# A change to a kernel

A Trainium2 kernel in Tile. Each change is traced through the code before it is run; then its result is given, and at the end why.

## The inputs

From the reference program:

~~~python
D_MODEL = 1024
BATCH = 1
SEQ = 512
DEPTH = 2
GRID_W = 64
CTX_LEN = 256
QBLOCK = 128
ROPE_THETA = 10000.0
NORM_EPS = 1e-6
NEG_INF = -1e30
DIFF_HEADS = 4
DIFF_QK_DIM = 32
DIFF_V_DIM = 64
SWA_Q_HEADS = 4
SWA_KV_HEADS = 2
SWA_HEAD_DIM = 64
WINDOW = 128
MLA_HEADS = 4
MLA_Q_RANK = 192
MLA_KV_RANK = 128
MLA_NOPE_DIM = 64
MLA_ROPE_DIM = 32
MLA_V_DIM = 64
GQA_Q_HEADS = 4
GQA_KV_HEADS = 2
GQA_HEAD_DIM = 64
FFN_DIM = 2816
CONV_WIDTH = 3
N_MOD = 6
DIFF_COLS = 4 * DIFF_HEADS * DIFF_QK_DIM + DIFF_HEADS * DIFF_V_DIM
SWA_COLS = (SWA_Q_HEADS + 2 * SWA_KV_HEADS) * SWA_HEAD_DIM
MLA_COLS = MLA_Q_RANK + MLA_KV_RANK + MLA_ROPE_DIM
GQA_COLS = (GQA_Q_HEADS + 2 * GQA_KV_HEADS) * GQA_HEAD_DIM
IN_COLS = DIFF_COLS + SWA_COLS + MLA_COLS + GQA_COLS
MIX_WIDTH = (DIFF_HEADS * DIFF_V_DIM + SWA_Q_HEADS * SWA_HEAD_DIM
             + MLA_HEADS * MLA_V_DIM + GQA_Q_HEADS * GQA_HEAD_DIM)
kernel_name = "hybrid_head_group_diffusion_trunk"
def setup_inputs(seed: int = 0) -> dict:
    key = jax.random.key(seed)
    keys = iter(jax.random.split(key, 32))
    L, D = DEPTH, D_MODEL
    def normal(shape, scale):
        return jax.random.normal(next(keys), shape, jnp.float32) * scale
    def gain(shape):
        return 1.0 + normal(shape, 0.05)
    return {
        "x": normal((BATCH, SEQ, D), 1.0),
        "c": normal((BATCH, D), 1.0),
        "ctx": normal((BATCH, CTX_LEN, D), 1.0),
        "c_ctx": normal((D,), 1.0),
        "w_mod": normal((L, D, N_MOD * D), 0.5 * D ** -0.5),
        "b_mod": normal((L, N_MOD * D), 0.01),
        "g_mix_pre": gain((L, D)),
        "g_mix_post": gain((L, D)),
        "g_ffn_pre": gain((L, D)),
        "g_ffn_post": gain((L, D)),
        "w_in": normal((L, D, IN_COLS), D ** -0.5),
        "diff_lam_q1": normal((L, DIFF_QK_DIM), 0.1),
        "diff_lam_k1": normal((L, DIFF_QK_DIM), 0.1),
        "diff_lam_q2": normal((L, DIFF_QK_DIM), 0.1),
        "diff_lam_k2": normal((L, DIFF_QK_DIM), 0.1),
        "diff_g_sub": gain((L, DIFF_V_DIM)),
        "swa_sink": normal((L, SWA_Q_HEADS), 1.0),
        "mla_g_q": gain((L, MLA_Q_RANK)),
        "mla_g_kv": gain((L, MLA_KV_RANK)),
        "mla_w_uq": normal((L, MLA_Q_RANK, MLA_HEADS * (MLA_NOPE_DIM + MLA_ROPE_DIM)), MLA_Q_RANK ** -0.5),
        "mla_w_ukv": normal((L, MLA_KV_RANK, MLA_HEADS * (MLA_NOPE_DIM + MLA_V_DIM)), MLA_KV_RANK ** -0.5),
        "gqa_g_q": gain((L, GQA_HEAD_DIM)),
        "gqa_g_k": gain((L, GQA_HEAD_DIM)),
        "w_out": normal((L, MIX_WIDTH, D), MIX_WIDTH ** -0.5),
        "ffn_w_up": normal((L, D, 2 * FFN_DIM), D ** -0.5),
        "ffn_conv_w": normal((L, CONV_WIDTH, 2 * FFN_DIM), CONV_WIDTH ** -0.5),
        "ffn_conv_b": normal((L, 2 * FFN_DIM), 0.01),
        "ffn_w_down": normal((L, FFN_DIM, D), FFN_DIM ** -0.5),
    }
def setup_inputs(seed=0):
    import zlib
    import numpy as np
    out = dict(_drawn_inputs(seed))
    spreads = {}
    factors = {'g_mix_pre': 2.896,
     'g_ffn_post': 2.824,
     'diff_lam_k1': 3.392,
     'diff_lam_q2': 6.309,
     'diff_lam_k2': 8.0,
     'diff_g_sub': 13.042,
     'swa_sink': 64.0,
     'mla_g_q': 8.0,
     'mla_g_kv': 6.954,
     'gqa_g_q': 8.0,
     'gqa_g_k': 8.0,
     'ffn_conv_b': 8.0}
    for name, (base, spread) in spreads.items():
        noise = np.random.default_rng([zlib.crc32(name.encode()), seed]).standard_normal(out[name].shape)
        drawn = base * np.exp(spread * noise) if base else spread * noise
        out[name] = jnp.asarray(drawn.astype(out[name].dtype))
    for name, factor in factors.items():
        out[name] = (out[name] * factor).astype(out[name].dtype)
    return out
~~~

## The kernel

This version passes the check below. Parts that the changes do not touch are left out, as marked.

~~~python
import math
from contextlib import ExitStack
import numpy as np
import concourse.bacc as bacc
import concourse.bass as bass
import concourse.tile as tile
from concourse import mybir
from concourse.bass_utils import run_bass_kernel_spmd
F32 = mybir.dt.float32
F32R = mybir.dt.float32r
AF = mybir.ActivationFunctionType
ALU = mybir.AluOpType
AX = mybir.AxisListType
PSUM = bass.MemoryType.PSUM
DRAM = bass.MemoryType.DRAM
P = 128
D = 1024
KD = D // P
# ... lines 19 to 25 stand in the diff
EPS = 1e-6
NEG = -1e30
def _rot_rows(nheads, dim, half):
    n = dim // 4
    return [(h, a, half, i) for h in range(nheads) for a in range(2) for i in range(n)]
# ... lines 31 to 33 left out
    for half in range(2):
# ... lines 35 to 53 left out
    kr = _rot_cols(o2 + 320, (0,), 32)
# ... lines 55 to 59 left out
DQ0, DK0, DQ1, DK1, SQ0, SQ1, SK, GQ0, GQ1, GK, ML0, ML1, ML2 = range(13)
# ... lines 61 to 73 left out
PC_LAYER = {}
# ... lines 75 to 94 left out
    rope = np.ascontiguousarray(np.stack([c64, s64, c32, s32], 1))
# ... lines 96 to 101 left out
    mask = np.ascontiguousarray(m[:, 1:6]).reshape(P, 5 * P)
# ... lines 103 to 108 left out
def host_arrays(inp):
# ... lines 110 to 114 left out
    tiles, (vd, vs) = _in_cols()
# ... lines 116 to 132 left out
    a["wup"] = _ktiles(f["ffn_w_up"].reshape(L, D, 2 * NF, P).transpose(0, 2, 1, 3))
# ... lines 134 to 140 left out
    for l in range(L):
# ... lines 142 to 152 left out
        mq = np.ones((P, 2), np.float32)
# ... lines 154 to 164 left out
def _rot_cols_mla():
    out = []
    for half in range(2):
        for h in range(4):
            for ax in range(2):
                for i in range(8):
                    out.append(h * 96 + ax * 16 + half * 8 + i)
# ... lines 172 to 189 stand in the diff
        self.dump = dump or {}
        self.ps = {}
    def pcc(self, l, name, j=0, n=1):
        o, _ = PC_LAYER[name]
        return self.pc[l][:, o + j:o + j + n]
    def split(self, src, hi, lo, eng):
        self.nc.scalar.activation(out=hi, in_=src, func=AF.Copy)
        eng.tensor_tensor(out=lo, in0=src, in1=hi.bitcast(F32), op=ALU.subtract)
    def weights(self, src, cols, pool=None, tags=("wh", "wl"), bufs=2, eng=None, raw="wr"):
        nc = self.nc
        raw = (self.wp if raw == "wr" else pool).tile([P, 1024], F32, tag=raw, bufs=2, name="wr")
        self.gate = nc.sync.dma_start(out=raw[:, :cols], in_=src)
        hi = (pool or self.wp).tile([P, 1024], F32R, tag=tags[0], bufs=bufs, name="wh")
        lo = (pool or self.wp).tile([P, 1024], F32R, tag=tags[1], bufs=bufs, name="wl")
        self.split(raw[:, :cols], hi[:, :cols], lo[:, :cols], eng or nc.gpsimd)
        return hi, lo
    def mm3(self, ps, lh, ll, rh, rl, first, last):
        mm = self.nc.tensor.matmul
        mm(ps, lh, rh, start=first, stop=False)
# ... lines 209 to 215 stand in the diff
    def wide(self, name, tag="A"):
        p, n = self.ps[tag]
        return p.tile([P, 1024], F32, tag=tag, bufs=n, name=name)
    def rsqrt(self, ss, n, inv):
        nc = self.nc
        v, y, w = (self.sp.tile([P, 12], F32, tag=t, bufs=2, name=t)[:, :n] for t in ("rs_v", "rs_y", "rs_w"))
# ... lines 222 to 225 left out
        for _ in range(3):
# ... lines 227 to 234 left out
        ps = self.bank(tag)
# ... lines 236 to 238 left out
    def run(self):
        tc, nc, I = self.tc, self.nc, self.I
        with ExitStack() as st:
            cp = st.enter_context(tc.tile_pool(name="const", bufs=1))
# ... lines 243 to 245 left out
            self.tail = []
            self.wp = st.enter_context(tc.tile_pool(name="wp", bufs=2))
            self.hp = st.enter_context(tc.tile_pool(name="hp", bufs=2))
            self.sp = st.enter_context(tc.tile_pool(name="small", bufs=2))
# ... lines 250 to 271 stand in the diff
                    h, up = self.wout(l, tiles, ma, s2.enter_context(tc.tile_pool(name=f"wo{l}", bufs=1, reuse_waits="tile")))
            with tc.tile_pool(name=f"ffn{l}", bufs=1, reuse_waits="tile") as fp:
                return self.ffn_main(l, tiles, fp, h, up)
    def start(self, ma, fp):
        nc, I, cp = self.nc, self.I, self.cp
        self.mods = [cp.tile([P, 6, KD, 2], F32, name=f"mods{l}") for l in range(L)]
# ... lines 278 to 282 left out
        ct = cp.tile([P, KD, 2], F32, name="ct")
# ... lines 284 to 301 left out
        sc = self.sp.tile([P, KD, 2], F32, tag="sc0", bufs=1, name="sc0")
# ... lines 303 to 375 left out
        nc, I, cp = self.nc, self.I, self.cp
# ... lines 377 to 409 left out
        cb = [fp.tile([P, D], F32, name=f"cb{v}") for v in range(2)]
# ... lines 411 to 414 left out
    def mod_steps(self, fp, l, chunks, cb, bufs=2, vs=(0, 1), pool=lambda f, v: False):
        nc = self.nc
        out = []
        def one(ch, f, v, raw, last):
            m = self.mods[l][:, ch, f, v:v + 1]
            if pool(f, v):
                nc.gpsimd.tensor_tensor(out=raw, in0=raw, in1=cb[v], op=ALU.mult)
                nc.scalar.activation(out=raw, in_=raw, func=AF.Copy, accum_out=m)
            else:
                j = raw if last else fp.tile([P, D], mybir.dt.bfloat16, tag="junk", bufs=1, name="junk")
                nc.vector.scalar_tensor_tensor(out=j, in0=raw, scalar=1.0, in1=cb[v], op0=ALU.mult, op1=ALU.mult, accum_out=m)
        def step(ch, f, vv):
            def go():
                raw = fp.tile([P, D], F32, tag="wm", bufs=bufs, name="wm")
                nc.sync.dma_start(out=raw, in_=self.I["wmod"][l, ch, f])
                for v in vv:
                    one(ch, f, v, raw, v == vv[-1])
                m = self.mods[l][:, ch, f, 0:len(vv)]
                nc.vector.tensor_tensor(out=m, in0=m, in1=self.pcc(l, "bm", ch * KD + f).to_broadcast([P, len(vv)]), op=ALU.add)
            return go
        for ch in chunks:
            for f in range(KD):
                out.append(step(ch, f, vs if not isinstance(vs, dict) else vs[ch]))
        return out
# ... lines 439 to 443 left out
    def gates(self, l, kind, t, cg, pool, bufs):
        nc = self.nc
        v = t >= 4
        if v not in cg:
            c = self.sp.tile([P, KD], F32, tag="gate", bufs=2, name="gate")
            nc.vector.tensor_tensor(out=c, in0=self.mods[l][:, 2 if kind == "mix" else 5, :, int(v)],
                                    in1=self.pcc(l, "gmo" if kind == "mix" else "gfo", 0, KD), op=ALU.mult)
            dg = pool.tile([P, D], F32, tag="dgs", bufs=1, name="dgs").rearrange("p (k f) -> p k f", k=KD)
            nc.gpsimd.tensor_tensor(out=dg, in0=self.ident.unsqueeze(1).to_broadcast([P, KD, P]),
                                    in1=c.unsqueeze(2).to_broadcast([P, KD, P]), op=ALU.mult)
            cg[v] = pool.tile([P, D], F32, tag="cg", bufs=bufs, name="cg")
            for i in range(2):
                ps = self.bank("tr")
                nc.tensor.matmul(ps, self.onesp, dg[:, 4 * i:4 * i + 4].rearrange("p k f -> p (k f)"), start=True, stop=True)
                nc.scalar.activation(out=cg[v][:, i * 512:(i + 1) * 512], in_=ps, func=AF.Copy)
# ... lines 459 to 465 stand in the diff
            out[v] = (sc, self.mods[l][:, c0, :, v])
        return out
    def post_norm(self, y, cg, xsrc, dst, pool, eng):
        nc = self.nc
        x = pool.tile([P, D], F32, tag="xr", bufs=2, name="xr")
        nc.sync.dma_start(out=x, in_=xsrc)
        rs = self.rms(y, pool)
        nc.vector.scalar_tensor_tensor(out=dst, in0=y, scalar=rs, in1=cg, op0=ALU.mult, op1=ALU.mult)
        eng.tensor_tensor(out=dst, in0=dst, in1=x, op=ALU.add)
    def pre_norm(self, x, t, coef, h, pool):
        rs = self.rms(x, pool)
        xn = pool.tile([P, D], F32, tag="dgs", bufs=1, name="xn")
        self.nc.scalar.activation(out=xn, in_=x, func=AF.Copy, scale=rs)
        return lambda: self.by_feature(xn, t, coef, h, pool)
# ... lines 480 to 486 stand in the diff
            m = pool.tile([P, 4, P], F32, tag="m", bufs=2, name="m")
            for k in range(4):
                nc.tensor.transpose(ps[:, k * P:(k + 1) * P], x[:, (i + k) * P:(i + k + 1) * P], self.ident)
            for k in range(4):
                src, a, b = ps[:, k * P:(k + 1) * P], sc[:, i + k:i + k + 1], sh[:, i + k:i + k + 1]
# ... lines 492 to 496 left out
    def proj(self, l, m, h, n, mp, early=False, scale=1.0, sq=None):
        nc = self.nc
        hi, lo = self.early.pop(0) if early and self.early else self.weights(self.I["win"][l, m].rearrange("p k c -> p (k c)"), KD * P)
        wide = self.wide("pw") if early else None
# ... lines 501 to 512 left out
    def rope(self, p, tab, mp, rows=None):
        nc = self.nc
        ct, st = (self.ropet[:, 0], self.ropet[:, 1]) if tab == 64 else (self.ropet[:, 2], self.ropet[:, 3])
# ... lines 516 to 526 left out
    def hilo(self, p, n, mp, a=0, b=P):
        f = self.mq.tile([P, 2, T], F32R, tag="f", bufs=1, name="f")
        hi, lo = f[:, 0], f[:, 1]
# ... lines 530 to 532 left out
        return self.dp.tile([2, P, T], F32, tag="sc", bufs=16, name="sc")
    def op(self, mp):
        return mp.tile([P, 2, T], F32R, tag="op", bufs=4, name="op")
# ... lines 536 to 538 left out
        sq = self.mb.tile([P, T], F32, tag=ut, bufs=self.nb, name="sq")
# ... lines 540 to 543 left out
        rs = self.rsqrt(ss[:, :2 * nt], 2 * nt, 1.0 / 64)
# ... lines 545 to 577 left out
        vt = mp.tile([P, 6, 4, 2, 64], F32R, tag="v", bufs=2, name="vt")
# ... lines 579 to 589 left out
        hi, lo = (vt[:, t:t + 2, :, x, :].rearrange("p t h d -> p (t h) d") for x in range(2))
# ... lines 591 to 605 left out
    def rot(self, l, m, h, n, mp):
# ... lines 607 to 609 left out
        sq = fac = None
# ... lines 611 to 615 left out
        elif m == GK:
            p = self.proj(l, m, h, n, mp, sq=sq)
            rs = self.sums([(sq, P)], n, self.sel[:, 0:2], 64)
# ... lines 619 to 624 left out
        sc = self.scratch()
        nj = 4 if tab == 32 else 2
        for hl in range(2):
            for x in range(2):
                self.gate = nc.sync.dma_start(out=sc[hl].rearrange("(j x i) n -> x j i n", x=2, j=nj)[x][:, :, :n], in_=f[hl][64 * x:64 * x + 64, :n].bitcast(F32))
        yield sc, fac
    def load32(self, sc, j, n, mp, order):
        o = self.op(mp)
        for b, hl in enumerate(order):
# ... lines 634 to 653 stand in the diff
        k0, nk = keys
        full = self.wide("s")
        base = 0
        if mask is not None:
            base = S - (nk - C)
            segs = [(base, S - base, k0), (S, C, S)]
# ... lines 660 to 670 left out
        ps = full[:, base:base + nk]
        st = self.sp.tile([P, 4], F32, tag="st", bufs=8, name="st")
        mx, nm, rs, es = (st[:, i:i + 1] for i in range(4))
        if fac is None:
# ... lines 675 to 677 left out
            scale = 1.0
        else:
            scale, ns = fac
            nc.vector.tensor_reduce(out=mx, in_=ps[:, :nk], axis=AX.X, op=ALU.max)
            nc.vector.tensor_tensor(out=nm, in0=mx, in1=ns, op=ALU.mult)
        pt = self.mb.tile([P, T], F32, tag="P", bufs=self.nb, name="P")
        nc.scalar.activation(out=pt[:, :nk], in_=ps[:, :nk], func=AF.Exp, bias=nm, scale=scale, accum_out=rs)
        if sink is not None:
            nc.scalar.activation(out=es, in_=sink[0], func=AF.Exp, bias=nm, scale=1.0)
# ... lines 687 to 695 stand in the diff
            pos = {kt: i * P for i, kt in enumerate(kts)}
            ptile = []
            for j in range(2):
                qt = 2 * c + j
                m = (2 - qt + c) * P if banded and not ctxq else None
                fc = fac and fac(qt)
                a, ra = self.softmax(mp, passes[0], qt * P, keys, fc, sink, m)
                nk = keys[1]
                if len(passes) == 2:
                    b, rb = self.softmax(mp, passes[1], qt * P, keys, fc, sink, m)
                    nc.gpsimd.tensor_scalar(out=b[:, :nk], in0=b[:, :nk], scalar1=rb, scalar2=self.lam[l], op0=ALU.mult, op1=ALU.mult)
                    nc.vector.scalar_tensor_tensor(out=a[:, :nk], in0=a[:, :nk], scalar=ra, in1=b[:, :nk], op0=ALU.mult, op1=ALU.subtract)
                else:
# ... lines 709 to 715 stand in the diff
            after()
# ... lines 717 to 722 stand in the diff
        n = 0
        total = 2 * len(kts)
        for i in range(0, len(kts), 2):
            pair = kts[i:i + 2]
            w = len(pair) * 256
            tp = self.bank("tp")
# ... lines 729 to 734 left out
            for a, kt in enumerate(pair):
                vw = vt[:, kt, vh].rearrange("p x d -> p (x d)")
                for t in (ph, pl):
                    nc.tensor.matmul(po[:, :256], vw, t[:, a * 256:(a + 1) * 256], start=n == 0, stop=n == total - 1)
                    n += 1
        tmp = self.mb.tile([P, 256], F32, tag="to", bufs=1, name="to")[yrow:yrow + 64]
        dst = y[yrow:yrow + 64, c * 256:(c + 1) * 256]
# ... lines 742 to 764 stand in the diff
            for m in ms:
                if isinstance(m, int):
                    g = self.rot(l, m, h, T if m in keys else TQ, mp)
                    if m == GK:
                        next(g)
                        held.append(g)
                        continue
                    sc[m], fac[m] = next(g)
                    while held:
                        sc[GK], _ = next(held.pop())
                else:
# ... lines 776 to 781 stand in the diff
                y["d"] = self.ytile(mp)
            q = self.load32(sc[(DQ0, DQ1)[half]], hh, TQ, mp, (0, 0, 1, 1))
# ... lines 784 to 826 stand in the diff
                        rest[3 * KD - self.left]()
                        self.left -= 1
        def mask():
            raw = self.mq.tile([P, T], F32, tag="p", bufs=PP[self.l], name="mraw")
            self.mask = self.mq.tile([P, 5 * P], F32R, name="mask")
            self.nc.sync.dma_start(out=raw[:, :5 * P], in_=self.I["mask"])
            self.nc.gpsimd.tensor_copy(self.mask, raw[:, :5 * P])
        mla = {}
        ms = self.mla(l, h, TQ, mp, mla)
        def late():
            with self.tc.issue_after(self.gate.ins):
                if not l:
                    self.cb = self.cond(self.mq)
                self.late()
        def first_out():
            self.wo = [self.weights(self.I["wout"][l, k], D) for k in self.order[:2]]
# ... lines 843 to 848 stand in the diff
            if step in blocks:
# ... lines 850 to 862 stand in the diff
        for hl in range(2):
            for x in range(2):
                if rows == 64:
                    nc.sync.dma_start(out=sc[hl].rearrange("(j x i) n -> x j i n", x=2, i=16)[x][:, :, :n], in_=f[hl][64 * x:64 * x + 64, :n].bitcast(F32))
# ... lines 867 to 869 left out
    def mla(self, l, h, TQ, mp, res):
        nc, I = self.nc, self.I
# ... lines 872 to 874 left out
        sq = self.mq.tile([P, 2, T], F32, tag="f", bufs=1, name="sq")
# ... lines 876 to 879 left out
        tmp = [self.hp.tile([P, KD * S], F32R, tag="hx", name="mt") for _ in range(2)]
        kvh, kvl, cqh, cql = (tmp[0][:, i * T:(i + 1) * T] for i in range(4))
        cq = [(cqh, cql), [tmp[1][:, i * T:(i + 1) * T] for i in range(2)]]
        self.split(ckv, kvh, kvl, nc.vector)
        self.rope(c1, 32, mp, rows=64)
        kr = self.hilo(c1, T, mp, 64, P)
# ... lines 886 to 888 left out
        vt = mp.tile([P, 6, 4, 2, 64], F32R, tag="v", bufs=2, name="vt")
# ... lines 890 to 901 left out
        for pr in range(2):
# ... lines 903 to 911 left out
        qr = self.mq.tile([P, T], F32, tag="p", bufs=PP[self.l], name="qr")
# ... lines 913 to 929 left out
        sc = self.scratch()
        nc.sync.dma_start(out=sc[:, :, :n].rearrange("h p n -> p h n"), in_=f[:, :, :n].bitcast(F32))
        return sc
    def token_mm(self, ps, ah, al, bh, bl, first, last):
        mm = self.nc.tensor.matmul
        for i, (a, b) in enumerate(((ah, bh), (ah, bl), (al, bh))):
            for c in (slice(0, 512), slice(512, 1024)):
                mm(ps[:, c], a, b[:, c], start=first and i == 0, stop=last and i == 2)
    order = (0, 1, 2, 3, 6, 7, 4, 5)
    def out_operands(self, l, mp, TQ, tag, stage):
        if not self.yh or len(self.yh) == KD:
            self.yh = {}
        t = self.op(mp).rearrange("p x n -> p (x n)") if tag == "op" else mp.tile([P, 4 * T], F32R, tag="v", bufs=2, name="yv")
        for i in range(0, t.shape[1] // T, 2):
            k = self.order[len(self.yh)]
            self.yh[k] = hi, lo = [t[:, (i + x) * T:(i + x + 1) * T] for x in range(2)]
            raw = stage()
            self.nc.sync.dma_start(out=raw[:, :TQ], in_=self.ys[l][k][:, :TQ])
            self.split(raw[:, :TQ], hi[:, :TQ], lo[:, :TQ], self.nc.vector)
    def wout(self, l, tiles, ma, wop):
        nc, I = self.nc, self.I
        TQ = P * len(tiles)
        ws = dict(zip(self.order, self.wo))
        for j, k in enumerate(self.order[2:]):
# ... lines 954 to 963 stand in the diff
        pss = {}
        for i, t in enumerate(tiles):
            c = slice(t * P, (t + 1) * P)
            ts = tiles[:2] if i == 0 else tiles[i:i + 1] if i > 1 else ()
# ... lines 968 to 973 left out
            x = wop.tile([P, D], F32, tag="x1", bufs=2, name="x1")
            g = self.gates(l, "mix", t, cg, wop, 1)
            rest = [f() for f in pend]
            self.post_norm(ps, g, (self.xs if l else I["xn"])[t], x, wop, nc.vector)
            nc.sync.dma_start(out=self.xs[t], in_=x)
# ... lines 979 to 985 stand in the diff
                f()
            pend = [lambda x=x, t=t: self.pre_norm(x, t, coef[t >= 4], h, wop)]
        self.up_part(*up[0], h, s2)
        self.up_part(*up[1], h, s1)
        pend[0]()()
        self.up_part(*up[1], h, s2)
        return h, up
    def up_part(self, m, ps, w, h, *segs):
# ... lines 994 to 1005 stand in the diff
        todo = None
        pend = []
        su = ExitStack()
        self.psum(su, f"psA{l}", A=2)
        up = su.enter_context(self.tc.tile_pool(name=f"up{l}", bufs=1, reuse_waits="tile"))
        for gi, sz in enumerate(sizes):
            gt, dw = [], []
            for i in range(i, i + sz):
                uv = []
                for m in (i, NF + i):
                    if early:
                        _, ps, w = early[0]
                        self.up_part(*early.pop(0), h, (3 * P, P))
# ... lines 1019 to 1039 stand in the diff
                        if todo is None:
                            cb = self.cond(up)
                            todo = self.mod_steps(up, 0, (5,), cb) + self.mod_steps(up, 1, (1, 0), cb)
                            todo += self.mod_steps(up, 1, (2, 3, 4, 5), cb, vs=(0,))
                        for _ in range(3):
                            if todo:
                                todo.pop(0)()
            i += 1
            fin = gi == len(sizes) - 1
            if fin:
                su.close()
# ... lines 1051 to 1071 stand in the diff
                if f"xf{l}" in self.dump:
                    nc.gpsimd.dma_start(out=self.dump[f"xf{l}"][t * P:(t + 1) * P], in_=y)
                if last:
                    nc.sync.dma_start(out=self.out[t], in_=y)
                    continue
# ... lines 1077 to 1081 left out
        if not last:
            self.earlyv = self.vweights(l + 1, 0), {}
            raw = self.wp.tile([P, 1024], F32, tag="wr", bufs=2, name="vr")
            for i, t in enumerate((4, 0)):
                ps = self.wide("ve", "dn")[:, :512]
                self.vpair(ps, t, self.earlyv[0], hn)
                r = self.earlyv[1][t] = raw[:, i * 512:(i + 1) * 512]
                nc.scalar.activation(out=r, in_=ps, func=AF.Copy)
                if i == 0:
                    pend[0]()()
        su.close()
# ... lines 1093 to 1099 stand in the diff
        Prog(tc, I, out).run()
    r = run_bass_kernel_spmd(nc, [arrays], core_ids=[0])
    o = np.asarray(r.results[0]["out"])
    return o.reshape(1, S, D)
~~~

## The check

Each version is built for the chip and then run in the instruction-level simulator with its race detector on. The run must end, and the outputs must be finite and agree with the reference within bounds. A version can fail by a data race, a semaphore race, a deadlock, NaN or inf, wrong values, a read of memory that it has not written, or a refusal by the build. The simulator fills memory that was never written with NaN and refuses most reads of bytes that still belong to an earlier tile. Tile gives a tile its slot at its first write; tiles of one tag take their slots in the order in which the code first writes them, while other ready work may be reordered; a deadlock over slots is found when the kernel is built. The race detector takes semaphore waits and drains, with what follows from them, as order. Queue order serves between TensorE's matmuls and transposes, except in the row-tile case below; on another engine it does not order a compute instruction's write after an earlier compute instruction's read, whatever the distance. It also counts as data races, when nothing orders them, two engines on one PSUM bank and 32-partition quadrant, reads included; two matmuls from different row tiles of one tiling mode into one bank and quadrant; and two Pool instructions in which different Q7 cores both read or both write the same 16 partitions, the cores being counted from each operand's start partition. A wait on an engine's compute instruction covers its earlier compute instructions. Most reads of SBUF or PSUM bytes last written under another tensor's name are refused, padding included.

## Change 1, to the kernel above

~~~diff
--- before.py
+++ after.py
@@ -19,7 +19,6 @@
 S = 512
 C = 256
 T = S + C
-GAP = 2
 L = 2
 FFN = 2816
 NF = FFN // P
@@ -172,18 +171,18 @@
     return out
 I32 = mybir.dt.int32
 PB, PP = (5, 5), (3, 3)
-ORDER = ("DQ0 DK0 late +4 Vd DQ1 SK d0 mask DK1 +3 SQ0 d1 +1 GK Vs +23 d2 s0 d3 GQ1 SQ1 GQ0 +1 s1 s2 g0 mla g1 "
-         "s3 g2 +8 g3 mla +7 mla l0 l1 l2 out l3 +1",
+ORDER = ("DQ0 DK0 late +4 Vd DQ1 SK d0 mask DK1 +3 SQ0 d1 +1 GK Vs +6 GQ0 SQ1 d2 cs0 cs1 GQ1 cs2 cs3 d3 +4 mla cg0 cg1 "
+         "cg2 +4 mla cg3 +2 mla cl0 cl1 cl2 cl3 ctx s0 s1 s2 s3 g0 g1 g2 g3 l0 l1 l2 l3 rest out",
          "DQ0 Vd DK0 DK1 GQ0 mask Vs DQ1 SQ1 d0 SK d1 d2 GK GQ1 SQ0 d3 s0 s1 s2 mla mla g0 g1 g2 s3 mla out g3 "
          "l0 l1 l2 l3")
 class Hidden:
-    def __init__(self, pool):
-        self.x = [pool.tile([P, KD, S], F32R, tag="hx", name="hx") for _ in range(2)]
-        self.c = [pool.tile([P, KD, C + GAP], F32R, tag="hc", name="hc") for _ in range(2)]
+    def __init__(self, pool, x=True, c=True):
+        if x:
+            self.x = [pool.tile([P, KD, S], F32R, tag="hx", name="hx") for _ in range(2)]
+        if c:
+            self.c = [pool.tile([P, KD, C], F32R, tag="hc", name="hc") for _ in range(2)]
     def seg(self, part, k, o, n):
-        return self.x[part][:, k, o:o + n] if o < S else self.c[part][:, k, GAP + o - S:GAP + o - S + n]
-    def gapped(self, part, k):
-        return self.c[part][:, k]
+        return self.x[part][:, k, o:o + n] if o < S else self.c[part][:, k, o - S:o - S + n]
 class Prog:
     def __init__(self, tc, I, out, dump=None):
         self.tc, self.nc, self.I, self.out = tc, tc.nc, I, out
@@ -209,7 +208,8 @@
         mm(ps, lh, rl, start=False, stop=False)
         mm(ps, ll, rh, start=False, stop=last)
     def bank(self, tag):
-        return self.ps[tag][0].tile([P, 512], F32, tag=tag, bufs=self.ps[tag][1], name=tag)
+        p, n, tag = (self.ps[tag] + (tag,))[:3]
+        return p.tile([P, 512], F32, tag=tag, bufs=n, name=tag)
     def psum(self, st, name, **tags):
         p = st.enter_context(self.tc.tile_pool(name=name, bufs=1, space=PSUM, reuse_waits="tile"))
         self.ps.update({k: (p, v) for k, v in tags.items()})
@@ -250,22 +250,26 @@
             self.dp = st.enter_context(tc.tile_pool(name="dram", bufs=1, space=DRAM))
             self.xs = self.dp.tile([T // P, P, D], F32, name="xs")
             self.ys = [self.dp.tile([KD, P, T], F32, name=f"ys{l}") for l in range(L)]
+            self.fc = self.dp.tile([C // P, P, D], F32, name="fc")
             h = None
             for l in range(L):
                 h = self.layer(l, h)
     def layer(self, l, h):
         self.l, self.nb = l, PB[l]
         tc = self.tc
-        tiles = [0, 1, 2, 3] if l == L - 1 else [4, 5, 0, 1, 2, 3]
+        tiles = [0, 1, 2, 3]
         with ExitStack() as st:
             with tc.tile_pool(name=f"mixa{l}", bufs=1, reuse_waits="tile") as ma:
                 with ExitStack() as s2:
-                    self.psum(s2, f"psM{l}", A=2, pj=1, po=1, tp=2)
-                    self.mq = s2.enter_context(tc.tile_pool(name=f"mixp{l}", bufs=1, reuse_waits="tile"))
+                    sp = s2.enter_context(ExitStack())
+                    self.psum(sp, f"psM{l}", A=2, pj=1, po=1, tp=2)
                     if l == 0:
                         with tc.tile_pool(name="pre", bufs=1, reuse_waits="tile") as fp:
                             h = self.start(ma, fp)
-                    self.mix(l, h, P * len(tiles), ma)
+                    self.mb = s2.enter_context(tc.tile_pool(name=f"mixb{l}", bufs=1, reuse_waits="tile"))
+                    sq = s2.enter_context(ExitStack())
+                    self.mq = sq.enter_context(tc.tile_pool(name=f"mixp{l}", bufs=1, reuse_waits="tile"))
+                    self.mix(l, h, S if l else T, ma, sp, sq)
                 self.psum(st, f"psD{l}", dn=2)
                 with ExitStack() as s2:
                     self.psum(s2, f"psT{l}", tr=4)
@@ -459,7 +463,7 @@
         return cg[v]
     def coefs(self, l, kind, tiles):
         c0, out = (0 if kind == "mix" else 3), {}
-        for v in ((1, 0) if tiles[0] >= 4 else (0,)):
+        for v in sorted({int(t >= 4) for t in tiles}, reverse=True):
             sc = self.sp.tile([P, KD], F32, tag="coef", bufs=2, name="coef")
             self.nc.vector.scalar_tensor_tensor(out=sc, in0=self.mods[l][:, c0 + 1, :, v], scalar=1.0,
                                                 in1=self.pcc(l, "gmp" if kind == "mix" else "gfp", 0, KD), op0=ALU.add, op1=ALU.mult)
@@ -480,7 +484,7 @@
     def by_feature(self, x, t, coef, h, pool):
         nc = self.nc
         sc, sh = coef
-        o = t * P if t < 4 else GAP + (t - 4) * P
+        o = t * P if t < 4 else (t - 4) * P
         hi, lo = (a[:, :, o:o + P] for a in (h.x if t < 4 else h.c))
         for i in (0, 4):
             ps = self.bank("tr")
@@ -634,20 +638,20 @@
             self.gate = self.nc.sync.dma_start(out=o[32 * b:32 * b + 32, :, :n].bitcast(F32),
                                    in_=sc[hl, 64 * j:64 * j + 64, :n].rearrange("(j r) n -> r j n", r=32))
         return o
-    def loadq(self, sc, n, mp):
+    def loadq(self, sc, c, mp):
         o = self.op(mp)
         for hl in range(2):
-            self.nc.sync.dma_start(out=o[64 * hl:64 * hl + 64, :, :n].bitcast(F32), in_=sc[hl, :, :n].rearrange("(j r) n -> r j n", r=64))
+            self.nc.sync.dma_start(out=o[64 * hl:64 * hl + 64, :, c].bitcast(F32), in_=sc[hl, :, c].rearrange("(j r) n -> r j n", r=64))
         return o
-    def loadk(self, sc, j, n, mp):
+    def loadk(self, sc, j, c, mp):
         o = self.op(mp)
         for b in range(2):
-            self.gate = self.nc.sync.dma_start(out=o[64 * b:64 * b + 64, :, :n].bitcast(F32), in_=sc[:, 64 * j:64 * j + 64, :n].rearrange("h r n -> r h n"))
+            self.gate = self.nc.sync.dma_start(out=o[64 * b:64 * b + 64, :, c].bitcast(F32), in_=sc[:, 64 * j:64 * j + 64, c].rearrange("h r n -> r h n"))
         return o
-    def loadm(self, sc, r, rs, a, n, mp):
+    def loadm(self, sc, r, rs, a, c, mp):
         o = self.op(mp)
-        self.nc.sync.dma_start(out=o[0:64, :, :n].bitcast(F32), in_=sc[:, 64 * r:64 * r + 64, :n].rearrange("h r n -> r h n"))
-        self.gate = self.nc.sync.dma_start(out=o[64:96, :, :n].bitcast(F32), in_=rs[:, a:a + 32, :n].rearrange("h r n -> r h n"))
+        self.nc.sync.dma_start(out=o[0:64, :, c].bitcast(F32), in_=sc[:, 64 * r:64 * r + 64, c].rearrange("h r n -> r h n"))
+        self.gate = self.nc.sync.dma_start(out=o[64:96, :, c].bitcast(F32), in_=rs[:, a:a + 32, c].rearrange("h r n -> r h n"))
         return o
     def softmax(self, mp, passes, qcol, keys, fac, sink=None, mask=None):
         nc = self.nc
@@ -687,9 +691,9 @@
             nc.vector.tensor_tensor(out=rs, in0=rs, in1=es, op=ALU.add)
         nc.vector.reciprocal(out=rs, in_=rs)
         return pt, rs
-    def attend(self, l, mp, passes, vt, vh, yrow, y, TQ, fac=None, sink=None, banded=False, after=None, late=False):
-        nc = self.nc
-        for c in range(TQ // 256):
+    def attend(self, l, mp, passes, vt, vh, yrow, y, chunks, fac=None, sink=None, banded=False, after=None, late=False):
+        nc = self.nc
+        for c in chunks:
             ctxq = c == 2
             keys = (S, C) if ctxq else ((c * P, 3 * P + C) if banded else (0, T))
             kts = [4, 5] if ctxq else ([c, c + 1, c + 2, 4, 5] if banded else list(range(6)))
@@ -709,7 +713,9 @@
                     nc.gpsimd.tensor_scalar(out=a[:, :nk], in0=a[:, :nk], scalar1=ra, scalar2=1.0, op0=ALU.mult, op1=ALU.mult)
                 ptile.append(a)
             self.flush()
+            self.beside(4.4)
             self.values(c, kts, pos, ptile, vt, vh, yrow, y)
+            self.beside(4.4)
         if after and late:
             self.tail.append(after)
         elif after:
@@ -717,6 +723,12 @@
     def flush(self):
         while self.tail:
             self.tail.pop(0)()
+    def beside(self, us):
+        self.due += us
+        while self.side and self.due > 0:
+            self.due -= next(self.side, 1e9)
+            if self.due < -1e8:
+                self.side = None
     def values(self, c, kts, pos, ptile, vt, vh, yrow, y):
         nc = self.nc
         po = self.bank("po")
@@ -742,23 +754,19 @@
         nc.scalar.activation(out=tmp, in_=po[64:128, :256], func=AF.Copy)
         nc.scalar.activation(out=dst, in_=po[0:64, :256], func=AF.Copy)
         nc.gpsimd.tensor_tensor(out=dst, in0=dst, in1=tmp, op=ALU.add)
-    def yout(self, l, kt, y, TQ):
-        self.nc.sync.dma_start(out=self.ys[l][kt][:, :TQ], in_=y[:, :TQ])
-        if f"y{l}" in self.dump:
-            self.nc.gpsimd.dma_start(out=self.dump[f"y{l}"][kt * P:(kt + 1) * P, :TQ], in_=y[:, :TQ])
+    def yout(self, l, kt, y, c):
+        self.nc.sync.dma_start(out=self.ys[l][kt][:, c], in_=y[:, c])
     def ytile(self, mp):
         return self.mb.tile([P, T], F32, tag="y", bufs=2, name="y")
-    def mix(self, l, h, TQ, mp):
+    def mix(self, l, h, TQ, mp, sp, sq):
         tc, nc, I = self.tc, self.nc, self.I
-        with ExitStack() as st:
-            self.mb = st.enter_context(tc.tile_pool(name=f"mixb{l}", bufs=1, reuse_waits="tile"))
-            self.ropet = self.mq.tile([P, 4, S], F32, name="ropet")
-            with tc.issue_after(self.gate.ins):
-                nc.sync.dma_start(out=self.ropet, in_=I["rope"])
-            nsink = self.sp.tile([P, 4], F32, tag="nsink", bufs=1, name="nsink")
-            nc.vector.tensor_scalar(out=nsink, in0=self.pcc(l, "sink", 0, 4), scalar1=-1.0, scalar2=None, op0=ALU.mult)
-            self.streams(l, h, TQ, mp, nsink)
-    def streams(self, l, h, TQ, mp, nsink):
+        self.ropet = self.mq.tile([P, 4, S], F32, name="ropet")
+        with tc.issue_after(self.gate.ins):
+            nc.sync.dma_start(out=self.ropet, in_=I["rope"])
+        nsink = self.sp.tile([P, 4], F32, tag="nsink", bufs=1, name="nsink")
+        nc.vector.tensor_scalar(out=nsink, in0=self.pcc(l, "sink", 0, 4), scalar1=-1.0, scalar2=None, op0=ALU.mult)
+        self.streams(l, h, TQ, mp, nsink, sp, sq)
+    def streams(self, l, h, TQ, mp, nsink, sp, sq):
         sc, v, y, fac = {}, {}, {}, {}
         keys = (DK0, DK1, SK, GK)
         def P_(*ms):
@@ -776,6 +784,9 @@
                     v[m] = self.vproj(l, "ds".index(m), h, mp)
         ops = {}
         held = []
+        self.side, self.due = None, 0.0
+        full = range(TQ // 256)
+        X, CT = slice(0, S), slice(S, T)
         def diff(hd):
             half, hh = divmod(hd, 2)
             if hh == 0:
@@ -784,43 +795,43 @@
             k = self.load32(sc[(DK0, DK1)[half]], hh, T, mp, (0, 1, 0, 1))
             def fin(yt=y["d"]):
                 self.headnorm(yt, TQ, self.gsub[l], 2, mp, 64, "po", "P")
-                self.yout(l, half, yt, TQ)
-            self.attend(l, mp, [[(q[:, m], k[:, m], P)] for m in range(2)], v["d"], hd, 64 * hh, y["d"], TQ, after=fin if hh else None, late=True)
-        def grouped(kind, hd):
+                self.yout(l, half, yt, slice(0, TQ))
+            self.attend(l, mp, [[(q[:, m], k[:, m], P)] for m in range(2)], v["d"], hd, 64 * hh, y["d"], full, after=fin if hh else None, late=True)
+        def grouped(kind, hd, chunks, cq, ck):
             j, r = divmod(hd, 2)
             kb, qb = (SK, (SQ0, SQ1)[j]) if kind == "s" else (GK, (GQ0, GQ1)[j])
             if r == 0:
-                ops[kind, "k"] = self.loadk(sc[kb], j, T, mp)
-                ops[kind, "q"] = self.loadq(sc[qb], TQ, mp)
+                ops[kind, "k"] = self.loadk(sc[kb], j, ck, mp)
+                ops[kind, "q"] = self.loadq(sc[qb], cq, mp)
                 y[kind] = self.ytile(mp)
             q, k = ops[kind, "q"], ops[kind, "k"]
             ps = [[(q[:, r], k[:, 0], P), (q[:, r], k[:, 1], P)]]
-            after = (lambda yt=y[kind]: self.yout(l, (2 if kind == "s" else 6) + j, yt, TQ)) if r else None
+            after = (lambda yt=y[kind]: self.yout(l, (2 if kind == "s" else 6) + j, yt, cq)) if r else None
             if kind == "s":
-                self.attend(l, mp, ps, v["s"], j, 64 * r, y[kind], TQ, sink=(self.pcc(l, "sink", hd), nsink[:, hd:hd + 1]), banded=True, after=after)
+                self.attend(l, mp, ps, v["s"], j, 64 * r, y[kind], chunks, sink=(self.pcc(l, "sink", hd), nsink[:, hd:hd + 1]), banded=True, after=after)
             else:
                 fq = fac[qb]
-                self.attend(l, mp, ps, v["s"], 2 + j, 64 * r, y[kind], TQ, lambda t: [fq[:, i, 2 * t + r:2 * t + r + 1] for i in range(2)], after=after)
+                self.attend(l, mp, ps, v["s"], 2 + j, 64 * r, y[kind], chunks, lambda t: [fq[:, i, 2 * t + r:2 * t + r + 1] for i in range(2)], after=after)
         def stage():
             return self.mb.tile([P, T], F32, tag="P", bufs=self.nb, name="yr")
-        def latent(hd):
+        def latent(hd, chunks, cq, ck):
             pr, r = divmod(hd, 2)
             if r == 0:
                 y["m"] = self.ytile(mp)
-            k = self.loadm(mla["k"][pr], r, mla["kr"], 0, T, mp)
-            q = self.loadm(mla["q"][pr], r, mla["qr"], 32 * hd, TQ, mp)
+            k = self.loadm(mla["k"][pr], r, mla["kr"], 0, ck, mp)
+            q = self.loadm(mla["q"][pr], r, mla["qr"], 32 * hd, cq, mp)
             self.attend(l, mp, [[(q[:, 0], k[:, 0], 96), (q[:, 0], k[:, 1], 96), (q[:, 1], k[:, 0], 96)]], mla["v"], hd,
-                        64 * r, y["m"], TQ, lambda t: [mla["f"][:, i, t:t + 1] for i in range(2)],
-                        after=(lambda yt=y["m"]: self.yout(l, 4 + pr, yt, TQ)) if r else None)
-            if hd == 1:
-                self.out_operands(l, mp, TQ, "v", lambda: self.wp.tile([P, 1024], F32, tag="wr", bufs=2, name="yr"))
+                        64 * r, y["m"], chunks, lambda t: [mla["f"][:, i, t:t + 1] for i in range(2)],
+                        after=(lambda yt=y["m"]: self.yout(l, 4 + pr, yt, cq)) if r else None)
+            if hd == 1 and cq == X:
+                self.out_operands(l, mp, S, "v", lambda: self.wp.tile([P, 1024], F32, tag="wr", bufs=2, name="yr"))
         rest = []
         def more(k):
             if l:
                 return
             with self.tc.issue_after(self.gate.ins):
                 if not rest:
-                    rest.extend(self.mod_steps(self.mq, 0, (2, 4, 3), self.cb, 1, pool=lambda f, v: v))
+                    rest.extend(self.mod_steps(self.mq, 0, (2, 4, 3), self.cb, 3, pool=lambda f, v: v))
                     self.left = 3 * KD
                 for _ in range(k):
                     if self.left:
@@ -843,6 +854,15 @@
         def mla_step():
             self.flush()
             next(ms)
+        def ctx():
+            self.flush()
+            sq.close()
+            sp.close()
+            self.psum(sp, f"psN{l}", A=2, pj=2, po=1, tp=1)
+            self.ps["tr"] = self.ps["pj"] + ("pj",)
+            self.side = self.context(l)
+        def side_rest():
+            self.beside(1e6)
         blocks = ("DQ0", "DK0", "DQ1", "DK1", "SQ0", "SQ1", "SK", "GQ0", "GQ1", "GK")
         for step in ORDER[l].split():
             a, b = step[0], step[1:]
@@ -850,13 +870,15 @@
                 P_(blocks.index(step))
             elif a == "+":
                 more(int(b))
-            elif b.isdigit():
-                {"d": diff, "l": latent, "s": lambda hd: grouped("s", hd), "g": lambda hd: grouped("g", hd)}[a](int(b))
+            elif b[-1:].isdigit():
+                a, hd, part = (b[0], int(b[1:]), ((2,), CT, CT)) if a == "c" else (a, int(b), ((0, 1), X, slice(0, T)))
+                {"d": lambda hd, *_: diff(hd), "l": latent, "s": lambda *x: grouped("s", *x), "g": lambda *x: grouped("g", *x)}[a](hd, *part)
             else:
-                {"Vd": lambda: P_("d"), "Vs": lambda: P_("s"), "late": late, "mask": mask, "mla": mla_step, "out": first_out}[step]()
+                {"Vd": lambda: P_("d"), "Vs": lambda: P_("s"), "late": late, "mask": mask, "mla": mla_step, "out": first_out,
+                 "ctx": ctx, "rest": side_rest}[step]()
         self.flush()
         for _ in range(4):
-            self.out_operands(l, mp, TQ, "op", stage)
+            self.out_operands(l, mp, S, "op", stage)
     def rot_scratch(self, f, n, a, rows, w):
         sc = self.scratch()
         nc = self.nc
@@ -954,10 +976,7 @@
             ws[k] = self.weights(I["wout"][l, k], D, wop, ("woh", "wol"), 6, nc.vector if j % 2 else None, "wr" if j < 2 else "xr")
         self.out_operands(l, ma, TQ, "v", lambda: wop.tile([P, D], F32, tag="x1", bufs=2, name="yr"))
         yh = self.yh
-        h = Hidden(self.hp)
-        if tiles[0] >= 4:
-            for a in h.c:
-                nc.gpsimd.memset(a[:, :, 0:GAP].bitcast(F32), 0.0)
+        h = Hidden(self.hp, c=False)
         cg = {}
         coef = self.coefs(l, "ffn", tiles)
         pend = []
@@ -979,7 +998,7 @@
             if f"xm{l}" in self.dump:
                 nc.gpsimd.dma_start(out=self.dump[f"xm{l}"][c], in_=x)
             if t == tiles[-1]:
-                s1, s2 = ((0, 2 * P), (2 * P, P)) if l == L - 1 else ((S, C), (0, 3 * P))
+                s1, s2 = (0, 2 * P), (2 * P, P)
                 up = [(m, self.wide("ue", "dn"), self.weights(I["wup"][l, m].rearrange("p k c -> p (k c)"), KD * P)) for m in (0, NF)]
                 self.up_part(*up[0], h, s1)
             for f in rest:
@@ -994,12 +1013,87 @@
         hi, lo = w
         for o, n in segs:
             for k in range(KD):
-                hh, hl = (h.gapped(x, k) if o == S else h.seg(x, k, o, n) for x in range(2))
-                self.mm3(ps[:, o:o + hh.shape[1]], hi[:, k * P:(k + 1) * P], lo[:, k * P:(k + 1) * P], hh, hl, k == 0, k == KD - 1)
+                hh, hl = (h.seg(x, k, o, n) for x in range(2))
+                self.mm3(ps[:, o % S:o % S + n], hi[:, k * P:(k + 1) * P], lo[:, k * P:(k + 1) * P], hh, hl, k == 0, k == KD - 1)
+    def conv(self, l, m, ps, W, pool):
+        nc = self.nc
+        u = pool.tile([P, W], F32, tag="ut", bufs=4, name="ut")
+        nc.scalar.activation(out=u, in_=ps[:, :W], func=AF.Identity, bias=self.pcc(l, "cb", m), scale=self.pcc(l, "w1", m))
+        nc.vector.scalar_tensor_tensor(out=u[:, 1:W], in0=ps[:, 0:W - 1], scalar=self.pcc(l, "w0", m), in1=u[:, 1:W],
+                                       op0=ALU.mult, op1=ALU.add)
+        nc.vector.scalar_tensor_tensor(out=u[:, 0:W - 1], in0=ps[:, 1:W], scalar=self.pcc(l, "w2", m), in1=u[:, 0:W - 1],
+                                       op0=ALU.mult, op1=ALU.add)
+        return u
+    def glu(self, uv, W, pool, bufs):
+        nc = self.nc
+        a, v = uv
+        nc.scalar.activation(out=a, in_=a, func=AF.Silu)
+        nc.vector.tensor_tensor(out=a, in0=a, in1=v, op=ALU.mult)
+        gh, gl = (pool.tile([P, W], F32R, tag=t, bufs=bufs, name=t) for t in ("gh", "gl"))
+        self.split(a, gh, gl, nc.gpsimd)
+        return gh, gl
+    def context(self, l):
+        nc, I = self.nc, self.I
+        ct = (4, 5)
+        with self.tc.tile_pool(name="cw", bufs=1, reuse_waits="tile") as pool:
+            yc = pool.tile([P, KD, 2, C], F32R, name="yc")
+            for i in range(0, KD, 2):
+                k = self.order[i]
+                raw = pool.tile([P, 2, C], F32, tag="yr", bufs=2, name="yr")
+                nc.sync.dma_start(out=raw, in_=self.ys[l][k:k + 2, :, S:T].rearrange("k p n -> p k n"))
+                self.split(raw, yc[:, k:k + 2, 0], yc[:, k:k + 2, 1], nc.vector)
+            pss = {t: self.wide("wo") for t in ct}
+            for i, k in enumerate(self.order):
+                w = self.weights(I["wout"][l, k], D, eng=nc.vector if i % 2 else None)
+                for t in ct:
+                    b = slice((t - 4) * P, (t - 3) * P)
+                    self.token_mm(pss[t], yc[:, k, 0, b], yc[:, k, 1, b], *w, i == 0, i == KD - 1)
+                yield 2.8
+            h = Hidden(self.hp, x=False)
+            coef = self.coefs(l, "ffn", ct)
+            cg, rest = {}, []
+            for t in ct:
+                x = pool.tile([P, D], F32, tag="x1", bufs=2, name="x1")
+                g = self.gates(l, "mix", t, cg, pool, 1)
+                self.post_norm(pss[t], g, I["xn"][t], x, pool, nc.vector)
+                nc.sync.dma_start(out=self.xs[t], in_=x)
+                rest.append(self.pre_norm(x, t, coef[1], h, pool))
+                rest.pop(0)()
+                yield 4.0
+        with self.tc.tile_pool(name="cf", bufs=1, reuse_waits="tile") as pool:
+            acc = {t: pool.tile([P, D], F32, tag="acc", bufs=2, name="acc") for t in ct}
+            sz = 2
+            for gi in range(NF // sz):
+                gt, dw = [], []
+                for i in range(gi * sz, (gi + 1) * sz):
+                    uv = []
+                    for m in (i, NF + i):
+                        w = self.weights(I["wup"][l, m].rearrange("p k c -> p (k c)"), KD * P)
+                        ps = self.bank("pj")
+                        self.up_part(m, ps, w, h, (S, C))
+                        uv.append(self.conv(l, m, ps, C, pool))
+                        yield 2.9
+                    gt.append(self.glu(uv, C, pool, 4))
+                    dw.append(self.weights(I["wdn"][l, i], 1024, pool, ("dh", "dl"), 3))
+                for t in ct:
+                    b = slice((t - 4) * P, (t - 3) * P)
+                    for c in (slice(0, 512), slice(512, 1024)):
+                        ps = self.bank("pj")
+                        n = 0
+                        for (gh, gl), (wh, wl) in zip(gt, dw):
+                            for a, w in ((gh, wh), (gh, wl), (gl, wh)):
+                                nc.tensor.matmul(ps, a[:, b], w[:, c], start=n == 0, stop=n == 3 * sz - 1)
+                                n += 1
+                        if gi == 0:
+                            nc.scalar.activation(out=acc[t][:, c], in_=ps, func=AF.Copy)
+                        else:
+                            nc.vector.tensor_tensor(out=acc[t][:, c], in0=acc[t][:, c], in1=ps, op=ALU.add)
+                        yield 1.4
+            for t in ct:
+                nc.sync.dma_start(out=self.fc[t - 4], in_=acc[t])
     def ffn_main(self, l, tiles, fp, h, early):
         nc, I = self.nc, self.I
         last = l == L - 1
-        W = S if last else T + GAP
         acc = {t: fp.tile([P, D], F32, tag="x", bufs=6, name="acc") for t in tiles}
         sizes = [3, 3, 4, 4, 4, 4]
         i = 0
@@ -1019,21 +1113,9 @@
                     else:
                         ps = self.wide("up")
                         w = self.weights(I["wup"][l, m].rearrange("p k c -> p (k c)"), KD * P)
-                        self.up_part(m, ps, w, h, *(((0, S),) if last else ((S, C), (0, S))))
-                    u = up.tile([P, T + GAP], F32, tag="ut", bufs=4, name="ut")
-                    nc.scalar.activation(out=u[:, :W], in_=ps[:, :W], func=AF.Identity, bias=self.pcc(l, "cb", m), scale=self.pcc(l, "w1", m))
-                    nc.vector.scalar_tensor_tensor(out=u[:, 1:W], in0=ps[:, 0:W - 1], scalar=self.pcc(l, "w0", m), in1=u[:, 1:W],
-                                                   op0=ALU.mult, op1=ALU.add)
-                    nc.vector.scalar_tensor_tensor(out=u[:, 0:W - 1], in0=ps[:, 1:W], scalar=self.pcc(l, "w2", m), in1=u[:, 0:W - 1],
-                                                   op0=ALU.mult, op1=ALU.add)
-                    uv.append(u)
-                a, v = uv
-                nc.scalar.activation(out=a[:, :W], in_=a[:, :W], func=AF.Silu)
-                nc.vector.tensor_tensor(out=a[:, :W], in0=a[:, :W], in1=v[:, :W], op=ALU.mult)
-                gh = fp.tile([P, T + GAP], F32R, tag="gh", bufs=5, name="gh")
-                gl = fp.tile([P, T + GAP], F32R, tag="gl", bufs=5, name="gl")
-                self.split(a[:, :W], gh[:, :W], gl[:, :W], nc.gpsimd)
-                gt.append((gh, gl))
+                        self.up_part(m, ps, w, h, (0, S))
+                    uv.append(self.conv(l, m, ps, S, up))
+                gt.append(self.glu(uv, S, fp, 5))
                 dw.append(self.weights(I["wdn"][l, i], 1024, fp, ("dh", "dl"), 4))
                 if l == 0:
                     with self.tc.issue_after(self.gate.ins):
@@ -1051,21 +1133,26 @@
                 self.psum(su, f"psU{l}", tr=4)
                 up = su.enter_context(self.tc.tile_pool(name=f"fin{l}", bufs=1, reuse_waits="tile"))
                 cg = {}
-                for t in tiles:
+                both = tiles if last else [4, 5] + tiles
+                for t in both:
                     self.gates(l, "ffn", t, cg, up, 2)
                 if not last:
                     hn = Hidden(self.hp)
-                    coef = self.coefs(l + 1, "mix", tiles)
-            for t in tiles:
-                ps = self.wide("dn", "dn")
-                o = t * P + (GAP if t >= 4 else 0)
-                for k in range(sz):
-                    self.token_mm(ps, gt[k][0][:, o:o + P], gt[k][1][:, o:o + P], *dw[k], k == 0, k == sz - 1)
-                y = acc[t]
-                if gi == 0:
-                    nc.scalar.activation(out=y, in_=ps, func=AF.Copy)
+                    coef = self.coefs(l + 1, "mix", both)
+            for t in both if fin else tiles:
+                if t >= 4:
+                    y = fp.tile([P, D], F32, tag="x", bufs=6, name="acc")
+                    nc.sync.dma_start(out=y, in_=self.fc[t - 4])
                 else:
-                    nc.vector.tensor_tensor(out=y, in0=y, in1=ps, op=ALU.add)
+                    ps = self.wide("dn", "dn")
+                    o = t * P
+                    for k in range(sz):
+                        self.token_mm(ps, gt[k][0][:, o:o + P], gt[k][1][:, o:o + P], *dw[k], k == 0, k == sz - 1)
+                    y = acc[t]
+                    if gi == 0:
+                        nc.scalar.activation(out=y, in_=ps, func=AF.Copy)
+                    else:
+                        nc.vector.tensor_tensor(out=y, in0=y, in1=ps, op=ALU.add)
                 if not fin:
                     continue
                 self.post_norm(y, cg[t >= 4], self.xs[t], y, up, nc.vector if t == tiles[-1] else nc.gpsimd)
@@ -1093,7 +1180,7 @@
         return None if last else hn
 def kernel(**inputs):
     arrays = host_arrays(inputs)
-    nc = bacc.Bacc("TRN2", target_bir_lowering=False, num_devices=1)
+    nc = bacc.Bacc("TRN2", target_bir_lowering=False, num_devices=1, dynamic_dma_scratch_size=1024)
     I = {k: nc.dram_tensor(k, a.shape, mybir.dt.from_np(a.dtype), kind="ExternalInput").ap() for k, a in arrays.items()}
     out = nc.dram_tensor("out", [S // P, P, D], F32, kind="ExternalOutput").ap()
     with tile.TileContext(nc, schedule_with_timeline_sim=True) as tc:
~~~

### Trace

1. The diff, hunk by hunk.
- `GAP` goes; `ORDER[0]` gains `cs*`, `cg*`, `cl*`, `ctx`, `rest`.
- `Hidden` can skip `x` or `c`; `hc` is `[P, KD, C]`.
- `bank` takes an alias tag.
- New DRAM tile `fc`.
- `layer`: `tiles` is 0..3; `psM` sits in `sp`, `mixp` in `sq`, and `mixb` opens before `mixp`.
- `by_feature`: index without the gap; `coefs`: the `v` values come from all of `tiles`.
- `loadq/loadk/loadm`, `attend`, `yout`: column slices and chunk lists; new `beside`.
- `mix`, `streams`: chunked heads; `wm` gets bufs 3; `ctx` swaps in PSUM pool `psN`.
- `wout`: `Hidden(c=False)`, no memset.
- New `conv`, `glu`, `context` (pools `cw`, `cf`; tags `A`, `pj`, `wr`, `wh`, `wl`, `hc`).
- `ffn_main`: context rows come from `fc`.
- `dynamic_dma_scratch_size=1024`.

2. Are all `mod_steps` traced before `context` reads them? The `+` steps give 4+3+1+6+4+4+2 = 24 = `3 * KD`, all before `ctx`. Chunks 2, 4, 3 cover `gates(l, "mix")` (chunk 2) and `coefs(l, "ffn")` (chunks 3, 4), with both `v`. Projections: DQ0, DK0, DQ1, SK, DK1, SQ0, GK, GQ0, SQ1, GQ1, and three `mla` steps as before. `held` pops GK at GQ0, before `cg0`. `cs2` needs SQ1, and `cg2` needs GQ1; both precede. Closed.

3. Does `sq.close()` release something read later? `self.mask` is made by `self.mq.tile([P, 5 * P], F32R, name="mask")`, and `self.mq` is the pool entered on `sq`. `ctx` runs `sq.close()`, and `s0..s3` follow it in `ORDER[0]`. For `s0`, `part` is `((0, 1), X, slice(0, T))`, `banded=True`. In `attend`, c = 0, j = 0: `m = (2 - 0 + 0) * P = 256`, not None. `softmax` then takes `if mask is not None:`. The only printed producer of mask data is `self.mask`; the lines that consume it (660 to 670) are left out. The `cs` steps have `ctxq` true and `m = None`, so layer 0 reads the mask only after `ctx`.

4. What follows from step 3. The `mask` hunk is not in the diff, so the tile stays in `mixp0`, while every masked softmax of layer 0 moves past the close of that pool. After the close, `context` opens `cw` on top of `mixb0`, where `mixp0` stood. Trace order: `s0`, chunk 0 traces both masked softmaxes, then `self.beside(4.4)` starts the generator and opens `cw`. Chunk 1 and `s1..s3` trace masked softmaxes with `cw` or `cf` open, whose tiles (`yc`, `yr`, `x1`, `acc`, `dh`) take those bytes. So a tile of a closed pool is an operand. Either the builder refuses the access at the first trace, or the reads stay attached to the tile and hold its release back, or the read meets another tile's bytes.

5. Testing the middle reading. Tile's release of a tile depends on all its accessors, and the scheduling happens at the exit of the context, after all tracing. With `reuse_waits="tile"`, a `cw` or `cf` tile over the mask bytes would wait for the last mask read, in `s3`. Does `s3` in turn need the side stream? In `context`, `pss = {t: self.wide("wo") for t in ct}` takes tag `A` with 2 slots, and `softmax` takes `full = self.wide("s")` from the same tag.

6. Running tag `A` by hand. `beside(4.4)`: due 4.4; first `next` writes both `pss[4]` and `pss[5]` (`token_mm` for each t at i = 0), yields 2.8, due 1.6; second `next`, due −1.2. After `values`, due 3.2, then 0.4, then −2.4: four of eight k steps are traced. Chunk 1 of `s0` now writes a score tile, third on tag `A`. Both slots are held by `pss[4]` and `pss[5]`, whose last reads are `post_norm(pss[t], ...)`, after k steps 4 to 7. Those steps are traced later, so the question is whether they can run without chunk 1's softmax.

7. Dependencies of k steps 4 to 7 and `post_norm`. They need `weights` on `wr`, `wh`, `wl` (side stream only at this point, 2 slots each, freed by earlier k steps), `yc`, and `gates` on `bank("tr")`, which the alias `(p, 2, "pj")` turns into tag `pj`. `yc` reads `ys[0][k:k+2, :, S:T]` for k = 0, 2, 6, 4, written by `diff` (columns 0..T, flushed) and by the `cs`, `cg`, `cl` steps with `cq = CT`. None of it needs `A`, `P`, `tp` or `po`. Other ready work may be reordered, so k steps 4 to 7 and `post_norm(pss[4])` can be scheduled ahead and free a slot, unless `softmax` writes `pj` in its left-out lines. Tag `A` alone gives no certain cycle.

8. Joining steps 5 to 7. If a `cw` tile needed up to `post_norm` overlaps the mask, it waits for `s3`'s mask read, `s3` waits for a slot of `A`, and `A` waits for `post_norm`: a cycle. Sizes per partition in `cw`: `yc` 16384 B, `yr` 4096, `x1` 8192, `dgs` 4096, `cg` 4096, `xr` 8192, `m` 4096: 49152 B plus what `rms` takes. `mixp0` holds `ropet` 8192, `f` 6144, `p` 9216, `wm` 12288, `cb` 8192, `junk` 2048, `mask` 2560: 48640 B printed. `cw` is at least as large as the printed part of `mixp0`, so an overlap with the mask is likely wherever it lies. The mask cannot outlive `sq.close()` cleanly under any of the three readings.

9. `fac` tiles: `fq = fac[qb]` and `mla["f"]` are read after `ctx` too; their pool is in left-out lines.

10. PSUM banks. `psN`: A 2×2 + pj 2 + po 1 + tp 1 = 8. `sp` closes with `s2` before `psD` (4) and `psT` (4), and `psum` overwrites `self.ps["tr"]` with a pair. `up_part` with o = S writes `ps[:, 0:256]` of one bank, `start` at k = 0. The early segments (0,256), (256,128), (384,128) are unchanged from the last layer's form. In `conv` ScalarE and VectorE read one PSUM tile, which Tile serializes per bank. Closed.

11. Tags in SBUF. `dh/dl` bufs 3 against 2 live per group; `gh/gl` 4 against 2; `x` bufs 6 holds 4 `acc` plus 2 loads from `fc`. `hc` slots free after the first `mla` step. `fc` is written at the generator's end, forced by `rest`. `coef` returns keys 1 and 0, and `coef[t >= 4]` matches them. Tag `v`: `cl*` needs `mla["v"]` while `g3` still needs `v["s"]`; the two slots suffice since `v["d"]` ends at `d3`, and `out_operands` at `l1` comes after `g3`. `latent` loads only `CT` columns and reads chunk 2 only. The total SBUF cannot be formed from the printed lines. On the 1024 B scratch the Trainium skill says the carve-out holds SWDGE rings; the printed `nc.gpsimd.dma_start` calls are dump-only.

12. Forecast. The one fault certain on every schedule is the use of `self.mask` from `mixp0` after `sq.close()`, first in `s0`, chunk 0. It arises while tracing, ahead of the slot cycle of step 8, which is found at scheduling, and ahead of a stale read in the simulator. The version is expected to fail, most likely by a refusal of the builder on the released tile, with deadlock the next candidate.

Verdict before the run: the build refuses it (chance of passing: 10 in 100).

### Result

The version deadlocked.

~~~text
DeadlockException: Deadlock detected!
Tile nsink_11716 (needed by I-11717, InstTensorScalarPtr from kernel.py::767) is waiting for a slot of tag 'nsink' (without tag= or offset=, a tile's tag is its name) of pool 'small' (bufs=1); all of that tag's slots are held by nsink_391.
Tile wh_3740 (needed by I-3742, InstActivation from kernel.py::195) is waiting for a slot of tag 'wh' (without tag= or offset=, a tile's tag is its name) of pool 'wp' (bufs=2); all of that tag's slots are held by wh_3704, wh_3722.
Tile wr_3774 (needed by I-3775, InstDMACopy from kernel.py::200) is waiting for a slot of tag 'wr' (without tag= or offset=, a tile's tag is its name) of pool 'wp' (bufs=2); all of that tag's slots are held by wr_3738, wr_3756.
Tile op_6689 (needed by I-6690, InstDMACopy from kernel.py::649) is waiting for a slot of tag 'op' (without tag= or offset=, a tile's tag is its name) of pool 'mixa0' (bufs=4); all of that tag's slots are held by op_3643, op_3646, op_6401, op_6404.
If the tiles on a line above must be live at the same time, raise bufs= for their tag or give some of them another tag.
  line 1186, in kernel: with tile.TileContext(nc, schedule_with_timeline_sim=True) as tc:
~~~

## Trying a fix

Step 8 found this cycle. wh_3704 and wh_3722 are weights of k steps 0 and 1, stalled with yc on the mask's bytes; op_3643 and op_3646 are likely s0's operands, behind pss on tag A. The mask needs mixb0, which outlives sq.close().

~~~diff
--- before.py
+++ after.py
@@ -840,5 +840,5 @@
         def mask():
             raw = self.mq.tile([P, T], F32, tag="p", bufs=PP[self.l], name="mraw")
-            self.mask = self.mq.tile([P, 5 * P], F32R, name="mask")
+            self.mask = self.mb.tile([P, 5 * P], F32R, name="mask")
             self.nc.sync.dma_start(out=raw[:, :5 * P], in_=self.I["mask"])
             self.nc.gpsimd.tensor_copy(self.mask, raw[:, :5 * P])
~~~

With the mask in mixb0, no printed tile of mixp0 is read after ctx, so yc waits only for earlier work and pss can finish and free tag A. The sum of mixb and mixp is unchanged, but mixb beside cw grows by 2560 bytes per partition, and the total cannot be formed. A factor tile of left-out lines in mixp0 would bring the same cycle back. Passing is more likely than not. Chance of passing: 69 in 100.

The patched version passed the check.

The run confirms that the mask's pool was the fault; the patched version was not run on a chip. One line was changed, so nothing else shares the credit. The patch cures the fault for the check and keeps the whole change. It gives up 2560 bytes per partition in `mixb0`, held until the end of `mix` and so not free for `cw` or `cf`. The printed code shows no second place to mend. The message does not show the overlap of `yc` with the mask directly, and the lines of `softmax` that read the mask (660 to 670) are left out, so the late reads are inferred from its `mask` argument.

## Why change 1 failed

A tile's release waits for all its accessors, even when its pool is already closed, and tiles of one tag are first written in code order. A tile of the next pool that lands on those bytes can therefore hold up a tag that the late readers need. In the earlier kernel `mixp` closed only after `mix`, behind every mask read.

On a chip. The build stops while the instructions are being ordered, so no program exists and nothing reaches a chip.

The trace in hindsight. Steps 3 and 8 found the tile and the cycle. Step 12 misranked them: "most likely by a refusal of the builder on the released tile". Its "It arises while tracing" is false, since the late reads were accepted: the error comes at the exit of `TileContext`. For the same reason the use after `sq.close()` was not by itself the "one fault certain on every schedule"; it took the slot cycle to make it one. No printed line or rule shows such a refusal, while step 5 had stated that release follows all accessors and the check says slot deadlocks are found at build. That supported the deadlock.

Step 6 is false: "`beside(4.4)`: due 4.4". `self.due += us` also runs while `self.side` is None. The 24 chunks before `ctx` add 24 × 8.8 = 211.2, so the first call holds 215.6 against 219.6 of yields. All of `context` is traced inside `s0` chunk 0, the end of it by the second call, not "four of eight k steps". Hence step 11's "forced by `rest`" is also false, as is step 4's "with `cw` or `cf` open" (both pools are closed again before chunk 1 is traced), and step 7 tested a split that never occurs. The stall likely starts at the first k step.

The byte sums of step 8 recount correctly. Step 9 left the factor tiles open; the patched version passed without touching them. The runs showed no second fault.

To carry over. When a change closes a pool earlier or moves reads past its close, list each tile of that pool that is read after the close, and test whether a tile of the next pool on those bytes feeds a tag slot that those late readers must wait for. When running a pacing counter by hand, start it from its reset, not from its first visible effect.
